# A change to a kernel

A Trainium2 kernel in raw Bass. Each change is traced through the code before it is run; then its result is given, and at the end why.

## The inputs

From the reference program:

~~~python
D_MODEL = 1024
BATCH = 1
SEQ = 512
DEPTH = 2
PLE_DIM = 256
HEAD_DIM = 64
SB_WIDTH = D_MODEL // 4
SB_HEADS = SB_WIDTH // HEAD_DIM
MLA_WIDTH = D_MODEL // 2
MLA_HEADS = MLA_WIDTH // HEAD_DIM
MLA_NOPE_DIM = 64
MLA_ROPE_DIM = 32
MLA_V_DIM = HEAD_DIM
MLA_Q_RANK = 384
MLA_KV_RANK = 256
CONV_WIDTH = D_MODEL // 4
CONV_K = 3
MIX_WIDTH = SB_WIDTH + MLA_WIDTH + CONV_WIDTH
IN_SIZES = (SB_WIDTH, SB_WIDTH, SB_WIDTH,
            MLA_Q_RANK, MLA_KV_RANK, MLA_ROPE_DIM,
            CONV_WIDTH, CONV_WIDTH, CONV_WIDTH)
IN_WIDTH = sum(IN_SIZES)
D_FF = 2816
Q_BLOCK = 128
ROPE_BASE = 10000.0
EPS = 1e-6
NEG_INF = -1e30
N_HEADS_A = 12
N_KV_A = 4
IDX_HEADS = 8
IDX_DIM = 64
IDX_ROPE_DIM = 32
TOPK_MAX = 256
DIL_PATTERNS = ((128, 1), (512, 4), (2048, 16))
HEADS_PER_DIL = 4
N_MEM_HEADS = 4
MEM_TOKENS = 256
D_FF_2 = ((8 * D_MODEL // 3 + 255) // 256) * 256
BLK = 128
ROPE_THETA = 10000.0
NEG = -1e30
A_IN = sum(A_SIZES)
B_IN = sum(B_SIZES)
def setup_inputs(seed=0):
    out = dict(first_inputs(seed))
    for name, value in second_inputs(seed + 1).items():
        if name != "x":
            out[name + "_2"] = value
    return out
def setup_inputs(seed=0):
    import zlib
    import numpy as np
    out = dict(_drawn_inputs(seed))
    spreads = {}
    factors = {'g_mla_q': 6.565,
     'g_mla_kv': 4.512,
     'g_ple_pre': 3.488,
     'l0_norm_mix_2': 7.922,
     'l0_norm_mem_2': 8.0,
     'l0_norm_ffn_2': 7.766,
     'l1_norm_mix_2': 8.0,
     'l1_norm_mem_2': 22.373,
     'l1_norm_ffn_2': 21.551}
    for name, (base, spread) in spreads.items():
        noise = np.random.default_rng([zlib.crc32(name.encode()), seed]).standard_normal(out[name].shape)
        drawn = base * np.exp(spread * noise) if base else spread * noise
        out[name] = __import__('jax').numpy.asarray(drawn.astype(out[name].dtype))
    for name, factor in factors.items():
        out[name] = (out[name] * factor).astype(out[name].dtype)
    return out
~~~

## The kernel

This version passes the check below. Parts that the changes do not touch are left out, as marked.

~~~python
from contextlib import ExitStack, contextmanager
from dataclasses import dataclass
import numpy as np
import concourse.bass as bass
from concourse import mybir
P = 128
D, S, DEPTH = 1024, 512, 2
KD = D // P
QB = S // P
PLE = 256
HD = 64
FF = 2816
# ... lines 13 to 38 left out
RING = 4
# ... lines 40 to 57 left out
LOG_EXP = "natural_log_exp_and_others"
TWO_PI = 2.0 * np.pi
PI_A = float(np.float32(6.28125))
PI_B = float(int((TWO_PI - PI_A) * 2 ** 20) / 2 ** 20)
PI_C = float(TWO_PI - PI_A - PI_B)
ROUND = 12582912.0
@dataclass(frozen=True)
class Tally:
    name: str
class Counts:
    def __init__(self, engine, credit, trips):
        self.e, self.credit, self.trips = engine, credit, trips
        self.items, self.loops, self.calls = {}, [], 0
    def _value(self, s):
        v = self.items.get(s.name, 0)
        for i, per in self.loops:
            if per.get(s.name, 0):
                v = i * per[s.name] + v
        return v
    def full(self, s, k=1):
        self.items[s.name] = self.items.get(s.name, 0) + k
        return self._value(s) + self.credit.get(s.name, 0)
    def room(self, s, k=1):
        self.items[s.name] = self.items.get(s.name, 0) + k
        return self._value(s)
    def now(self, s):
        return self._value(s) + self.credit.get(s.name, 0)
    @contextmanager
    def loop(self, n):
        self.calls += 1
        key = (str(self.e.engine), self.calls)
        self.e.nop(nofuse=True)
        with self.e.Fori(0, n) as i:
            before = dict(self.items)
            self.loops.append((i, self.trips.get(key, {})))
            yield i
            self.loops.pop()
        per = {s: v - before.get(s, 0) for s, v in self.items.items()}
        self.trips[key] = per
        for s, v in per.items():
            self.items[s] = before.get(s, 0) + n * v
def program(nc, A, trips):
    ctx = ExitStack()
    at = [-(-nc.sbuf_base // 32) * 32]
    def region(n):
        o = at[0]
        at[0] += n
        assert at[0] <= nc.sbuf_usable_end, at[0]
        return o
    def sb(name, shape, dt=F32, offset=None):
        n = int(np.prod(shape[1:])) * (2 if dt == BF16 else 4)
        o = region(-(-n // 32) * 32) if offset is None else offset
        return nc.alloc_sbuf_tensor_at(name, list(shape), dt, offset=o)
    KB = 1024
    X = sb("X", [P, KD, S])
    HHo, HLo = region(16 * KB), region(16 * KB)
    HH = sb("HH", [P, KD, S], F32R, offset=HHo)
    HL = sb("HL", [P, KD, S], F32R, offset=HLo)
    slot_at = [region(8 * KB) for _ in range(RING)]
    RS = sb("RS", [P, S])
    RYo = region(2 * KB)
    RY = sb("RY", [P, S], offset=RYo)
    YSS = sb("YSS", [P, S])
    SQo = region(4 * KB)
    SQ = sb("SQ", [P, 2, S], offset=SQo)
    To = region(4 * KB)
    T = sb("T", [P, 2, S], offset=To)
    MRAW = sb("MRAW", [P, NM], offset=To)
    Yo = region(16 * KB)
    Y = sb("Y", [P, KD, S], offset=Yo)
    GS = Y[:, 0:2]
    DX = Y[:, 2:4].rearrange("p a n -> p (a n)")
    cf = sb("cf", [P, NC_F])
    mb = sb("mb", [P, NM], BF16)
    identb = sb("identb", [P, P], BF16)
    VALL = sb("VALL", [P, DEPTH * NV + NW])
    VL = sb("VL", [P, NV])
    tabM = sb("tabM", [P, 2, S])
    scalars = sb("scalars", [P, 4])
    zero, epsc, lnsc = (scalars[:, i:i + 1] for i in range(3))
# ... lines 138 to 145 stand in the diff
    HID = sb("HID", [P, KF, S], offset=ar)
# ... lines 147 to 153 stand in the diff
    DS = RY
    PROJ = sb("PROJ", [P, 20, S], offset=ar)
    QM = sb("QM", [P, MH, S], offset=ar + 40 * KB)
    tabF = sb("tabF", [P, 2, S], offset=ar + 40 * KB)
    tabI = sb("tabI", [P, 2, S], offset=ar + 44 * KB)
    score = [sb(f"score{b}", [P, (b + 1) * P], offset=ar + 48 * KB + b * (b + 1) * 256) for b in range(QB)]
    SEL = [sb(f"SEL{b}", [P, (b + 1) * P], BF16, offset=ar + 53 * KB + b * (b + 1) * 128) for b in range(QB)]
    CH = sb("CH", [P, KQ + KKV, S], F32R, offset=ar + 56 * KB)
    CL = sb("CL", [P, KQ + KKV, S], F32R, offset=ar + 66 * KB)
    NH = sb("NH", [P, KD, MEM], F32R, offset=ar + 56 * KB)
    NL = sb("NL", [P, KD, MEM], F32R, offset=ar + 64 * KB)
    KVM = sb("KVM", [P, 4, MEM], offset=ar + 72 * KB)
    VT = sb("VT", [P, 3, QB, 4 * HD], offset=ar + 76 * KB)
    VTM = VT[:, 1:3].rearrange("p a b c -> p (a b c)").rearrange("p (b c) -> p b c", b=QB)
    VMEM = {"dsa": sb("VMEMa", [P, MB, 4 * HD], offset=ar + 80 * KB), "dil": sb("VMEMb", [P, MB, 4 * HD], offset=ar + 48 * KB)}
    exch = sb("exch", [P, NE], offset=ar + 44 * KB)
    ST = sb("ST", [P, 2, 2, 4 * QB], offset=ar + 44 * KB + 1088)
    XT = sb("XT", [P, 2, 2, 4 * QB], offset=ar + 44 * KB + 1344)
    XD = sb("XD", [P, 2, 2, 4 * QB], offset=ar + 44 * KB + 1600)
    XM = sb("XM", [P, 2, QB, 2 * 4 * QB], offset=ar + 44 * KB + 1856)
    XN = sb("XN", [P, 2, 4 * QB], offset=ar + 44 * KB + 2880)
    XF = sb("XF", [P, 2, 4 * QB], offset=ar + 44 * KB + 3008)
    OH = {"dsa": sb("OHa", [P, KD, S], F32R, offset=ar + 56 * KB), "dil": sb("OHb", [P, KD // 2, S], F32R, offset=ar + 56 * KB), "mla": HH}
    OL = {"dil": sb("OLb", [P, KD // 2, S], F32R, offset=ar + 64 * KB), "mla": HL}
    OL["dsa"] = sb("OLa", [P, KD, S], F32R, offset=ar + 24 * KB)
    OH["mem_dil"], OL["mem_dil"] = OH["dil"], OL["dil"]
    PH = sb("PH", [P, 2, S], F32R, offset=HHo + 12 * KB)
    PL = sb("PL", [P, 2, S], F32R, offset=HLo + 12 * KB)
    PRAW = sb("PRAW", [P, 2, S], offset=HLo + 8 * KB)
    NRAW = sb("NRAW", [P, KD, MEM], offset=Yo)
    PR = sb("PR", [P, 8 * S], offset=Yo)
    PR2 = sb("PR2", [P, 8 * S], offset=HLo)
    PRM = sb("PRM", [P, 8 * MEM], offset=SQo)
    PRT = {"mla": sb("PRTa", [P, 4 * S], offset=SQo)}
    PRT["dsa"] = PRT["dil"] = PRT["mem_dil"] = sb("PRTb", [P, 8 * S], offset=HHo)
    SBE = [sb("SBE0", [P, 2, S], offset=SQo), sb("SBE1", [P, 2, S], offset=ar + 52 * KB)]
    SBL = sb("SBL", [P, 2, 10 * P], offset=Yo)
    SBW = sb("SBW", [P, 2, 10 * P], offset=HHo + 4 * KB)
    POSI = sb("POSI", [P, S], I32, offset=HLo)
    POSF = sb("POSF", [P, S], offset=HLo + 2 * KB)
    ARG = sb("ARG", [P, 2, S], offset=HLo + 4 * KB)
    newF = sb("newF", [P, 2, S], offset=HHo)
    newI = sb("newI", [P, 2, S], offset=HHo + 4 * KB)
    PA, PB, PC, PD = (ctx.enter_context(nc.psum_tensor(f"ps{x}", [P, 2, S], F32)) for x in "ABCD")
    MS_Y, MS_X = PD[:, 0], PD[:, 1]
    x_square = lambda k: Y[:, 0] if k == 0 else (PA[:, 1], MS_Y)[k % 2]
    credit = {}
    def sem(name, start=0):
        credit[name] = start
        return ctx.enter_context(nc.semaphore(name))
    landed = [sem(f"w_landed{j}") for j in range(RING + 4)]
    a_in, c_in, b_in, a2_in, d_in, ac_in = map(sem, ("a_in", "c_in", "b_in", "a2_in", "d_in", "ac_in"))
    sum_ready, part_hi, part_lo, part_used = map(sem, ("sum_ready", "part_hi", "part_lo", "part_used"))
    seeded, left_read, quad_scaled, quad_silu, quad_done = map(sem, ("seeded", "left_read", "quad_scaled", "quad_silu", "quad_done"))
    down_in = [sem(f"down_in{j}") for j in range(RING)]
    down_hi, down_lo = sem("down_hi"), sem("down_lo")
    bf_ready, tf_ready, th_ready, tl_ready = map(sem, ("bf_ready", "tf_ready", "th_ready", "tl_ready"))
    w_hi = sem("w_hi")
    w_split = sem("w_split")
    piece_used = sem("piece_used", AHEAD)
    x_in = [sem(f"x_in{k}") for k in range(4)]
    vec_in, cf_in, consts_in = sem("vec_in"), sem("cf_in"), sem("consts_in")
    consts_ok = sem("consts_ok")
    vec_ok = sem("vec_ok")
    dve_step = sem("dve_step")
    act_step = sem("act_step")
    x_ready, x_held = sem("x_ready"), sem("x_held")
    hh_ready, hl_ready = sem("hh_ready"), sem("hl_ready")
    sq_ready, sq_used = sem("sq_ready"), sem("sq_used", 2)
    xs_ready, xsum_ready = sem("xs_ready"), sem("xsum_ready")
    xms_ready = sem("xms_ready")
    rs_ready, ry_ready = sem("rs_ready"), sem("ry_ready")
    ysq_ready, yss_step, out_free = sem("ysq_ready"), sem("yss_step"), sem("out_free", 2)
    ms_ready = sem("ms_ready")
    half_out, half_sq, half_ms, half_ry = map(sem, ("half_out", "half_sq", "half_ms", "half_ry"))
    half_x, half_hh, half_hl = map(sem, ("half_x", "half_hh", "half_hl"))
    gs_ready, sg_ready, hidh_ready, hid_ready = map(sem, ("gs_ready", "sg_ready", "hidh_ready", "hid_ready"))
    gu_free = sem("gu_free")
    yb_ready = sem("yb_ready")
    pj_done = sem("pj_done", 2)
# ... lines 234 to 247 left out
    sel_ready, mask_ready = sem("sel_ready"), sem("mask_ready")
# ... lines 249 to 355 left out
        at = pair % turned_slots(which) * 2 * S + block * P
# ... lines 357 to 381 left out
        if which in ("mem_dsa", "mem_dil"):
# ... lines 383 to 1115 left out
        def attend(which, last_sums=None):
# ... lines 1117 to 1192 left out
        def heads_piece(which, slot, out, first_tile=0, done=piece_used):
# ... lines 1194 to 1202 left out
        def out_projection(which, normed=True):
# ... lines 1204 to 2122 left out
        def low_of(src, c, which="mla"):
# ... lines 2124 to 2157 left out
        def attend(which, steps=None):
# ... lines 2159 to 2488 left out
    at = ffns = 0
# ... lines 2490 to 2607 left out
~~~

## The check

Each version is built for the chip and then run in the instruction-level simulator with its race detector on. The run must end, and the outputs must be finite and agree with the reference within bounds. A version can fail by a data race, a semaphore race, a deadlock, NaN or inf, wrong values, a read of memory that it has not written, or a refusal by the build. The simulator fills memory that was never written with NaN and refuses most reads of bytes that still belong to an earlier tile.

## Change 1, to the kernel above

~~~diff
--- before.py
+++ after.py
@@ -138,8 +138,9 @@
     stat = sb("stat", [P, 8, 4])
     top8 = sb("top8", [P, QB, 8])
     WIT = sb("WIT", [P, QB, IDXH], offset=RYo)
+    region(-at[0] % 128 + 32 - 128)
     ar = region(88 * KB)
-    slot_at += [ar + 72 * KB, ar + 80 * KB, ar + 28 * KB, ar + 36 * KB, ar + 64 * KB, SQo, Yo + 8 * KB]
+    slot_at += [ar + 72 * KB, ar + 80 * KB, ar + 28 * KB, ar + 36 * KB, ar + 64 * KB - 160, SQo, Yo + 8 * KB]
     raw = [sb(f"raw{j}", [P, TILES * P], offset=o) for j, o in enumerate(slot_at)]
     WL = [sb(f"WL{j}", [P, TILES * P], F32R, offset=o) for j, o in enumerate(slot_at)]
     WH = [sb(f"WH{j}", [P, TILES * P], F32R, offset=o + 4 * KB) for j, o in enumerate(slot_at)]
@@ -147,7 +148,7 @@
     HIDL = sb("HIDL", [P, KF, S], F32R, offset=ar)
     HIDH = sb("HIDH", [P, KF, S], F32R, offset=ar + KF * 2 * KB)
     BF = sb("BF", [P, KD, S], offset=ar + 8 * KB)
-    sum_at = [ar + 48 * KB, ar + 56 * KB, ar + 72 * KB, ar + 80 * KB]
+    sum_at = [ar + 48 * KB - 256, ar + 56 * KB - 192, ar + 72 * KB - 96, ar + 80 * KB - 96]
     TF = [sb(f"TF{i}", [P, HALF_K, HALF], offset=o) for i, o in enumerate(sum_at)]
     TL = [sb(f"TL{i}", [P, HALF_K, HALF], F32R, offset=o) for i, o in enumerate(sum_at)]
     TH = [sb(f"TH{i}", [P, HALF_K, HALF], F32R, offset=o + 4 * KB) for i, o in enumerate(sum_at)]
~~~

### Trace

1. Hunks in order.
   - `region(-at[0] % 128 + 32 - 128)` runs just before `ar = region(88 * KB)`, so it moves the base of every arena view.
   - In `slot_at`, slot 8 goes from `ar + 64 * KB` to `ar + 64 * KB - 160`. This shifts raw8, WL8 and WH8.
   - `sum_at` loses 256, 192, 96 and 96 bytes, which shifts TF, TL and TH 0 to 3.
   - No semaphore, wait, loop or PSUM bank changes.

2. Sizes. SBE1 is used as 52K..56K. `WH` sits at `o + 4 * KB` and the ring regions are 8 KB, so a slot spans 8 KB. `TH` also sits at `o + 4 * KB`; a span of 8 KB is taken for a sum buffer too, from the old spacing of 48K, 56K and 72K, 80K.

3. Do the shifted buffers collide with each other? Relative to `ar`:
   - sum0 is 48K-256..56K-256.
   - sum1 is 56K-192..64K-192.
   - slot 8 is 64K-160..72K-160.
   - sum2 is 72K-96..80K-96.
   - sum3 is 80K-96..88K-96.

   The gaps are 64, 32, 64 and 0 bytes. This chain is disjoint, and the end stays inside 88K.

4. Slots 4 and 5 remain at 72K and 80K. sum2 used to match slot 4 exactly and sum3 slot 5. Now sum3 also covers the last 96 bytes of slot 4 (80K-96..80K). A pair (slot 4, sum3) live together would be new sharing. The code that picks slots during the sums is left out, so this stays open.

5. Slot 8 against its lower neighbours. OHb is 56K..64K and NH is 56K..64K, so slot 8 now takes their last 160 bytes. Their partners OLb and NL lie at 64K..72K, which slot 8 already covered, and each pair feeds the same products. A load into slot 8 therefore already had to stay clear of both pairs' use. CH (56K..66K) overlapped slot 8 before. Nothing new is shown here for OHb, NH or CH.

6. sum0 against what lies below 48K. The 256 bytes 48K-256..48K belong to QM tile 3, tabI's last row and HIDH tile 1 (HIDH starts at 44K, with 2 KB per tile). HIDH tiles from 2 on already overlapped sum0, but tile 1 did not. Whether its write is ordered after the last read of TF0 depends on left-out lines.

7. Now the new `region` call. In Python `-at[0] % 128` is `(-at[0]) % 128`. Every `sb` rounds to 32 and the start is rounded to 32, so `at[0] % 128` is 0, 32, 64 or 96. The argument is then:
   - 0: 0 + 32 - 128 = -96
   - 32: 96 + 32 - 128 = 0
   - 64: 64 + 32 - 128 = -32
   - 96: 32 + 32 - 128 = -64

   The argument is never positive, so the base stays or moves back. The assertion on `nc.sbuf_usable_end` cannot fail because of this line, so there is no refusal over space.

8. Which bytes lie behind the base? `WIT` has `offset=RYo` and takes no region, so the last allocation is `top8`, [P, 4, 8] F32 = 128 bytes. A move back by 32, 64 or 96 bytes puts the arena's first bytes on the last one, two or three of top8's four 32-byte blocks.

9. Who owns the first bytes of `ar`? HIDL, HID and PROJ tile 0, columns 0 to 7, 15 or 23. By name and shape (QB blocks of 8), top8 serves the score selection, next to `score` and `SEL`. Those live at 48K and 53K beside PROJ (0..40K), so PROJ appears to be live during selection. A top8 write would then strike PROJ tile 0 with no wait written for that pair, because the two names were disjoint before.

10. Can the residue be fixed as 32? stat is 8*4*4 = 128 bytes and top8 is 128, both 0 mod 128; scalars adds 32. The rest depends on `nc.sbuf_base`, NC_F, NM, NV and NW, which are not printed. One residue in four is harmless; three overlap.

11. Alignment of the new starts: all shifts are multiples of 32, so 4-byte operands stay element-aligned, as the Trainium skill's SBUF page asks. That closes legality.

12. Weighing. The shifted buffers form a coherent chain, which argues for a deliberate and workable layout. The backward region call is harmless only for one residue. Otherwise PROJ and top8 share bytes across accesses that no wait relates, which the race detector would meet before any output comparison. Steps 4 and 6 add smaller possible conflicts of the same kind. The forecast leans to a data race, with a pass not far behind.

Verdict before the run: it fails with a data race (chance of passing: 44 in 100).

### Result

The version failed with a data race.

~~~text
RaceCondition: Single-core race (core 0)
READ(PROJ_118) without proper synchronization with prior op WRITE(top8_67) which is DVE instruction #1802, but this READ is only synchronized with DVE instructions through #1800.
Prior Instruction I-26290 : DVE Max wait:S[dve_step]>=398 out=[dt.float32@top8_67_set+24:[[32, 128], [1, 8]]] in=[dt.float32@score3_125_set:[[512, 128], [1, 512]]]  update:S[dve_step]++1
Current Instruction I-13825 :  PE Matmult wait:S[sel_ready]>=1 out=[dt.float32@psA_set:[[1024, 128], [1, 128]]] in=[dt.float32@PROJ_118_set+3072:[[10240, 64], [1, 128]], dt.float32@PROJ_118_set:[[10240, 64], [1, 128]]] start_tensor_calc=True stop_tensor_calc=False tile_size=(64, 128) tile_position=(0, 0) 
~~~

## Trying a fix

Steps 8 and 9 found it: the Matmult reads PROJ_118 from column 0, while DVE Max #1802 writes top8_67+24, its last block; the read is ordered only through #1800. The `region` argument went negative. A repair must reach the same residue, 32 modulo 128, by moving forward.

~~~diff
--- before.py
+++ after.py
@@ -139,5 +139,5 @@
     top8 = sb("top8", [P, QB, 8])
     WIT = sb("WIT", [P, QB, IDXH], offset=RYo)
-    region(-at[0] % 128 + 32 - 128)
+    region((32 - at[0]) % 128)
     ar = region(88 * KB)
     slot_at += [ar + 72 * KB, ar + 80 * KB, ar + 28 * KB, ar + 36 * KB, ar + 64 * KB - 160, SQo, Yo + 8 * KB]
~~~

The argument is now 0, 32, 64 or 96, so the arena starts at or after the end of top8 and still lies at 32 modulo 128. The total grows by at most 96 bytes over the first version, which the assertion on `nc.sbuf_usable_end` may refuse. The shifted sum buffers and slot 8 stay as changed, and a race of theirs from steps 4 or 6 may have been hidden. A pass is somewhat more likely than either. Chance of passing: 66 in 100.

The patched version passed the check.

The run confirms that moving the base forward cures the fault: `PROJ` and `top8` share no byte, no order is added, and the residue that the change sought stays. It costs up to 96 bytes. "A repair must reach the same residue" by "moving forward" is too strong: `top8` could be given other bytes instead, with its old ones left free for the base to move back onto. The shifted `slot_at` and `sum_at` lines passed only together, and the patched version was not run on a chip.

## Why change 1 failed

The deciding rule is the allocator arithmetic in the code: `region` returns the old `at[0]` and adds its argument, and its assertion bounds only the top, so a negative argument hands out bytes already given. Before the change `ar` began where `top8` ended, so the pair needed no wait.

A chip may compute wrong values (not run): Max writes bytes that the matmul reads, and the Trainium skill's overview page calls unsynced concurrent access to the same memory a real hazard.

The trace in hindsight. Steps 7 to 9 decided it, and they hold: the argument "is never positive", `top8` lies behind the base, and "PROJ tile 0" is struck.

The result settles step 10's doubt as far as it can: the residue was not the harmless 32, though which of the other three it was stays unknown. Step 4's slot 4 against sum3 and step 6's HIDH against sum0 close for the checker, because the patched version keeps those offsets from `ar` and passes.

Step 9 guessed that PROJ is live during selection; the message bears that out, and it shows that no sufficient wait relates the pair. Step 2's 8 KB span for a sum buffer was a guess, since `HALF_K` and `HALF` are not printed.

Step 6 is wrong that HIDH tiles "from 2 on" already overlapped sum0: with the 8 KB span, sum0 covered tiles 2 to 5 only. It also missed that sum1, sum2 and sum3 newly reach back into HIDH tiles 5, 13 and 17, and step 5 missed that sum2 now takes the last 96 bytes below 72K, where OHa and OLb end. The pass of the patched version closes these for the checker too.

To carry over. When a bump allocator is given a computed pad, work out the expression for every possible residue: a negative value moves the next region back onto the last buffer, so name that buffer and the first view at the new base.
